# A change to a kernel

A Trainium2 kernel in raw Bass. Each change is traced through the code before it is run; then its result is given, and at the end why.

## The inputs

From the reference program:

~~~python
D_MODEL = 1024
BATCH = 1
SEQ = 256
DEPTH = 2
DEC_BATCH = 8
DEC_SEQ = 1
PAST_LEN = 2048
PAGE_SIZE = 128
GDN_HEAD_DIM = 128
GDN_HEADS = D_MODEL // GDN_HEAD_DIM
GDN_DK = GDN_HEAD_DIM
GDN_DV = GDN_HEAD_DIM
GDN_CONV = 4
GDN_CHUNK = 64
GDN_QK_W = GDN_HEADS * GDN_DK
GDN_V_W = GDN_HEADS * GDN_DV
GDN_CONV_CH = 2 * GDN_QK_W + GDN_V_W
GDN_IN_COLS = GDN_CONV_CH + GDN_V_W + 2 * GDN_HEADS
SC_WIDTH = 3
D_FF = ((8 * D_MODEL // 3) + 255) // 256 * 256
N_EXPERTS = 8
TOP_K = 2
D_FF_EXPERT = 7 * D_MODEL // 2
N_EVEN_LAYERS = (DEPTH + 1) // 2
N_ODD_LAYERS = DEPTH // 2
ALPHA = (2.0 * DEPTH) ** 0.25
BETA_INIT = (8.0 * DEPTH) ** -0.25
LN_EPS = 1e-5
NORM_EPS = 1e-6
kernel_name = 'hybrid_gdn_shortconv_moe_step'
_drawn_inputs = setup_inputs
def setup_inputs(seed: int = 0) -> dict:
    key = jax.random.key(seed)
    ks = jax.random.split(key, 24)
    nrm = lambda k, shape, s: jax.random.normal(k, shape, jnp.float32) * s
    dt = jnp.exp(jax.random.uniform(ks[9], (N_EVEN_LAYERS, GDN_HEADS), jnp.float32,
                                    minval=math.log(1e-3), maxval=math.log(1e-1)))
    return {
        'x_prompt': nrm(ks[0], (BATCH, SEQ, D_MODEL), 1.0),
        'x_sample': nrm(ks[1], (DEC_BATCH, DEC_SEQ, D_MODEL), 1.0),
        'state_gdn_S': nrm(ks[2], (N_EVEN_LAYERS, DEC_BATCH, GDN_HEADS, GDN_DK, GDN_DV), 0.1),
        'state_gdn_conv': nrm(ks[3], (N_EVEN_LAYERS, DEC_BATCH, GDN_CONV - 1, GDN_CONV_CH), 1.0),
        'state_sconv': nrm(ks[4], (N_ODD_LAYERS, DEC_BATCH, SC_WIDTH - 1, D_MODEL), 1.0),
        'ln_g': 1.0 + nrm(ks[5], (DEPTH, 2, D_MODEL), 0.02),
        'ln_b': nrm(ks[6], (DEPTH, 2, D_MODEL), 0.02),
        'gdn_w_in': nrm(ks[7], (N_EVEN_LAYERS, D_MODEL, GDN_IN_COLS), D_MODEL ** -0.5),
        'gdn_conv_w': nrm(ks[8], (N_EVEN_LAYERS, GDN_CONV, GDN_CONV_CH), GDN_CONV ** -0.5),
        'gdn_a_log': jnp.log(jax.random.uniform(ks[10], (N_EVEN_LAYERS, GDN_HEADS), jnp.float32,
                                                minval=1.0, maxval=16.0)),
        'gdn_dt_bias': dt + jnp.log(-jnp.expm1(-dt)),
        'gdn_norm_w': 1.0 + nrm(ks[11], (N_EVEN_LAYERS, GDN_DV), 0.02),
        'gdn_w_out': nrm(ks[12], (N_EVEN_LAYERS, GDN_V_W, D_MODEL), GDN_V_W ** -0.5 * BETA_INIT),
        'sc_w_in': nrm(ks[13], (N_ODD_LAYERS, D_MODEL, 3 * D_MODEL), D_MODEL ** -0.5),
        'sc_conv_w': nrm(ks[14], (N_ODD_LAYERS, SC_WIDTH, D_MODEL), SC_WIDTH ** -0.5),
        'sc_w_out': nrm(ks[15], (N_ODD_LAYERS, D_MODEL, D_MODEL), D_MODEL ** -0.5 * BETA_INIT),
        'ffn_w_gu': nrm(ks[16], (N_EVEN_LAYERS, D_MODEL, 2 * D_FF), D_MODEL ** -0.5),
        'ffn_w_down': nrm(ks[17], (N_EVEN_LAYERS, D_FF, D_MODEL), D_FF ** -0.5 * BETA_INIT),
        'moe_w_router': nrm(ks[18], (N_ODD_LAYERS, D_MODEL, N_EXPERTS), D_MODEL ** -0.5),
        'moe_w_gu': nrm(ks[19], (N_ODD_LAYERS, N_EXPERTS, D_MODEL, 2 * D_FF_EXPERT), D_MODEL ** -0.5),
        'moe_w_down': nrm(ks[20], (N_ODD_LAYERS, N_EXPERTS, D_FF_EXPERT, D_MODEL),
                          D_FF_EXPERT ** -0.5 * BETA_INIT),
    }
def setup_inputs(seed=0):
    import zlib
    import numpy as np
    out = dict(_drawn_inputs(seed))
    spreads = {}
    factors = {'gdn_norm_w': 7.139}
    for name, (base, spread) in spreads.items():
        noise = np.random.default_rng([zlib.crc32(name.encode()), seed]).standard_normal(out[name].shape)
        drawn = base * np.exp(spread * noise) if base else spread * noise
        out[name] = __import__('jax').numpy.asarray(drawn.astype(out[name].dtype))
    for name, factor in factors.items():
        out[name] = (out[name] * factor).astype(out[name].dtype)
    return out
~~~

## The kernel

This version passes the check below. Parts that the changes do not touch are left out, as marked.

~~~python
import concourse.bass as bass
from concourse import mybir
from contextlib import ExitStack
import math
D = 1024
KT = D // 128
NP, NS = 256, 8
N = NP + NS
HEADS = 8
CH = 128
NCH = NP // CH
LEVELS = 7
TAPS = 4
QKV = 3 * D
QT = QKV // 128
SCW = 3
FF = 2816
FT = FF // 128
EX = 8
FE = 3584
ALPHA = 4.0 ** 0.25
LN_EPS, NORM_EPS = 1e-5, 1e-6
SLOT = 2048
RAW, SPLIT = 7, 3
UNITS = FE // 512
EXPERT_SLOTS = 6 * UNITS
CAP = 128
TILES = -(-N // CAP)
# ... lines 29 to 34 left out
MOE0 = SCO0 + D // 256
WORDS = 53184
class Steps:
    def __init__(self, engine, semaphore, base=0):
        self.engine, self.semaphore, self.base, self.count = engine, semaphore, base, 0
    def __call__(self, instruction):
        instruction.then_inc(self.semaphore, 1)
        self.count += 1
        return instruction
    def wait(self):
        self.engine.wait_ge(self.semaphore, self.base + self.count)
def hybrid_step(nc, x_prompt, x_sample, state_gdn_S, state_gdn_conv, state_sconv, ln_g, ln_b, gdn_w_in,
# ... lines 47 to 50 left out
    ALU = mybir.AluOpType
    ACT = mybir.ActivationFunctionType
    X = mybir.AxisListType.X
    with ExitStack() as ctx:
        base = -(-nc.sbuf_base // 32) * 32
        ctx.enter_context(nc.sbuf_tensor("arena", [128, WORDS], F32))
        cursor = [base]
        def place(name, shape, dtype=F32, at=None):
            size = 4 * math.prod(shape[1:])
            size += -size % 32
            offset = cursor[0] if at is None else at
            if at is None:
                cursor[0] += size
            assert offset + size <= base + WORDS * 4, (name, offset + size - base)
            return nc.alloc_sbuf_tensor_at(name, shape, dtype, offset=offset)
        def sem(name):
            return ctx.enter_context(nc.semaphore(name))
# ... lines 68 to 70 left out
        ident = place("ident", [128, 128])
# ... lines 72 to 75 left out
        vecs = place("vecs", [128, KT, 27])
# ... lines 77 to 89 left out
        region = cursor[0]
# ... lines 91 to 93 left out
        T = place("T", [128, NCH, HEADS, CH])
# ... lines 95 to 98 left out
        TT = place("TT", [128, NCH, HEADS, CH])
        DM = place("DM", [128, NCH, HEADS, CH])
        a_at = cursor[0]
        AT = place("AT", [128, NCH, HEADS, CH])
        u_at = cursor[0]
        U = place("U", [128, 4, TAPS - 1 + N])
# ... lines 105 to 130 left out
        S = place("S", [128, HEADS, 128], at=u_at)
        gate_rows = nc.dram_tensor("gate_rows", [2, HEADS, NP], F32).ap()
        delta_rows = nc.dram_tensor("delta_rows", [HEADS, NS, 128], F32).ap()
# ... lines 134 to 154 left out
        xn = place("xn", [128, 3, D], at=region)
        acc = place("acc", [128, 3, D], at=region + 12 * D)
# ... lines 157 to 164 left out
        JOBS = EX * TILES
# ... lines 166 to 172 left out
        before = place("before", [128, EX, EX], at=tab_at + 2016)
# ... lines 174 to 177 left out
        flag = place("flag", [128, 8], at=tab_at + 2400)
# ... lines 179 to 189 left out
        gbw = place("gbw", [128, KT, 2, EX], at=tab_at + 3200)
        sgb = place("sgb", [128, 2, EX], at=tab_at + 3712)
        nmr = place("nmr", [128, 3], at=tab_at + 3776)
        seat_i = place("seat_i", [128, CAP], I32, at=tab_at + 3808)
        seat = place("seat", [128, CAP], at=tab_at + 4320)
        onehot = place("onehot", [128, 3, CAP], at=region + 24 * D)
        xf = place("xf", [128, KT, CAP], at=region + 28 * D)
        vec2_g = place("vec2_g", [128, D], at=region + 52 * D)
        vec2_b = place("vec2_b", [128, D], at=region + 56 * D)
        vec_g = place("vec_g", [128, D], at=region + 66 * D)
        vec_b = place("vec_b", [128, D], at=region + 70 * D)
        xgh = place("xgh", [128, KT, CAP], F32R, at=xs_at)
        xgl = place("xgl", [128, KT, CAP], F32R, at=xs_at + 4 * D)
        rows_b = place("rows_b", [128, 3, D], at=base + 2 * 4 * SLOT)
        zeros = place("zeros", [128, 256], at=zeros_at)
        tok = nc.dram_tensor("tok", [JOBS + 2, CAP, D], F32).ap()
        tok_rows = tok.rearrange("j p d -> (j p) d")
        bank = [ctx.enter_context(nc.psum_tensor(f"bank{i}", [128, 512], F32)) for i in range(8)]
        def heads(b):
            return bank[b][:, :].rearrange("p (h i) -> p h i", h=4)
        raw_in = [sem(f"raw_in{i}") for i in range(RAW)]
# ... lines 211 to 247 left out
        sgb_psum, nmr_ready, onehot_ready, xf_ready = (
            sem("sgb_psum"), sem("nmr_ready"), sem("onehot_ready"), sem("xf_ready"))
        logit_psum, top_ready, ex_ready, sel_ready, rank_psum, tiles_ready, xn_psum, xn_ready = (
            sem("logit_psum"), sem("top_ready"), sem("ex_ready"), sem("sel_ready"), sem("rank_psum"),
            sem("tiles_ready"), sem("xn_psum"), sem("xn_ready"))
        rows_ready, zero_out, scattered, xrow_in, xg_psum, xgh_ready, xgl_ready, acc_ready = (
            sem("rows_ready"), sem("zero_out"), sem("scattered"), sem("xrow_in"), sem("xg_psum"), sem("xgh_ready"),
            sem("xgl_ready"), sem("acc_ready"))
        y_last = sem("y_last")
        sgx_ready, hx_ready, ht_psum, hth_ready, htl_ready, y_sb, y_stored, a_in = (
            sem("sgx_ready"), sem("hx_ready"), sem("ht_psum"), sem("hth_ready"), sem("htl_ready"), sem("y_sb"),
            sem("y_stored"), sem("a_in"))
        b_in = [sem(f"b_in{i}") for i in range(3)]
        vec_in, var_ready, log_ready, rstd_ready, y_ready, y_out = (
            sem("vec_in"), sem("var_ready"), sem("log_ready"), sem("rstd_ready"), sem("y_ready"), sem("y_out"))
        def cols(w, at, n=256):
            return w[:, at:at + n].rearrange("(k p) f -> p k f", p=128)
# ... lines 265 to 274 left out
        def unit_first(u):
            return 0 if u == 0 else 4 + 6 * (u - 1)
        def down_first(u):
            return 8 + 6 * u if u < UNITS - 1 else EXPERT_SLOTS - 2
        def load(eng, n, src, before=0):
            r = n % RAW
            dst = raw[:, r, :].rearrange("p (k f) -> p k f", k=src.shape[1])
            if not isinstance(before, int) or n >= RAW:
                eng.wait_ge(slot_used, before + (n - RAW + 1))
            eng.dma_start(dst, src).then_inc(raw_in[r], 16)
        def split_high(eng, n, before=0, rounds=0):
            eng.wait_ge(raw_in[n % RAW], rounds + 16 * (n // RAW + 1))
            if n >= SPLIT:
                eng.wait_ge(slot_used, before + (n - SPLIT + 1))
            eng.activation(high[:, n % SPLIT, :], raw[:, n % RAW, :], ACT.Copy).then_inc(high_ready, 1)
        def split_low(eng, n, before=0):
            eng.wait_ge(high_ready, before + (n + 1))
            eng.tensor_tensor(low[:, n % RAW, :], raw[:, n % RAW, :], high[:, n % SPLIT, :].bitcast(F32),
                              ALU.subtract).then_inc(low_ready, 1)
# ... lines 294 to 310 left out
        def row_bank(tt, h):
            return 4 + tt if h == 0 else (0, 1, 7)[tt]
        def order(s, c, g):
            return 4 * (s - 1) + 2 * c + g + 1
        def halves(block, s, second):
            return block.rearrange("p h (n t r) -> p h n t r", t=2, r=1 << s)[:, :, :, second, :]
        def packed(b, part, s):
            return bank[b][:, 256 * part:256 * part + 256].rearrange("p (h n r) -> p h n r", h=4, r=1 << s)
        lns = [(0, 1), (1, 2), (2, None), (3, None)]
        def ln_row(l):
            return l, 4 + l
# ... lines 322 to 334 left out
                    def gate_up(u):
                        for w in range(2):
                            for kh in range(2):
                                n = MOE0 + unit_first(u) + 2 * w + kh
                                at = w * FE + 512 * u
                                load(sp_, n, moe_w_gu[0, bass.ds(e, 1), 512 * kh:512 * kh + 512, at:at + 512]
                                     .rearrange("a (k p) f -> p (a k) f", p=128), before=done)
                    def down(u):
                        for kh in range(2):
                            n = MOE0 + down_first(u) + kh
                            at = 512 * u + 256 * kh
                            load(sp_, n, moe_w_down[0, bass.ds(e, 1), at:at + 256, :]
                                 .rearrange("a (k p) f -> p (a k) f", p=128), before=done)
# ... lines 348 to 376 left out
        def _(pool):
# ... lines 378 to 433 left out
            def load_state(h):
                pool.dma_start(s0f[:, h % 2, :, :], state_gdn_S[0, :, h].rearrange("b k v -> k b v")).then_inc(sf_in[h % 2], 16)
                pool.dma_start(dB[:, h % 2, :, :], delta_rows[h:h + 1].to_broadcast([128, NS, 128])).then_inc(sf_in[h % 2], 16)
            load_state(0)
            load_state(1)
# ... lines 439 to 452 left out
            for l, at in ((0, vec2_g), (1, vec_g)):
                pool.dma_start(at[:, :], ln_g[1, l:l + 1, :].to_broadcast([128, D])).then_inc(vec_in, 16)
            for l, at in ((0, vec2_b), (1, vec_b)):
                pool.dma_start(at[:, :], ln_b[1, l:l + 1, :].to_broadcast([128, D])).then_inc(vec_in, 16)
            for a in range(2):
                ins = pool.tensor_tensor(gbw[:, :, a, :], wr[:, :, :], vecs[:, :, 4 * a + 2:4 * a + 3].to_broadcast([128, KT, EX]),
                                         ALU.mult)
            ins.then_inc(const_ready, 1)
            pool.wait_ge(stail_sb, 2)
            pool.dma_start(sconv_prompt[0, 0, :, :], stail_nat[0:2, :]).then_inc(stail_out, 16)
# ... lines 463 to 480 left out
            pool.tensor_copy(ebase[:, :], ebase_i[:, :]).then_inc(const_ready, 1)
            pool.wait_ge(slot_used, MOE0)
            pool.memset(ysb[:, 0:512], 0.0).then_inc(y_sb, 1)
            pool.memset(ysb[:, 512:1024], 0.0).then_inc(y_sb, 1)
            pool.wait_ge(y_sb, 2)
            pool.wait_ge(xn_ready, 6)
            pool.wait_ge(xg_psum, 2)
            pool.wait_ge(vec_in, 64)
            step(pool.tensor_tensor(xn[:, :, :], xn[:, :, :], vec2_g[:, :].rearrange("p (o d) -> p o d", o=1)
                                    .to_broadcast([128, 3, D]), ALU.mult))
            step.wait()
            step(pool.tensor_tensor(xn[:, :, :], xn[:, :, :], vec2_b[:, :].rearrange("p (o d) -> p o d", o=1)
                                    .to_broadcast([128, 3, D]), ALU.add))
            step.wait()
            pool.wait_ge(rows_ready, 1)
            pool.wait_ge(zero_out, 16 * (JOBS + 2))
            for c in range(2):
                for tt in range(3):
                    n_tok = 128 if tt < 2 else NS
                    pool.indirect_dma_start(
                        out=tok_rows, out_offset=bass.IndirectOffsetOnAxis(ap=row_i[0:n_tok, c, tt:tt + 1], axis=0),
                        in_=xn[0:n_tok, tt, :], in_offset=None).then_inc(scattered, 16)
            pool.tensor_scalar(acc[:, :, :], xn[:, :, :], ALPHA, None, ALU.mult).then_inc(acc_ready, 1)
            pool.wait_ge(scattered, 96)
            pool.wait_ge(tiles_ready, 1)
            final = pool.value_load(rounds_i[0:1, 1:2], min_val=EX - 1, max_val=JOBS - 1)
            def gather_rows(c, tt, to, semaphore):
                n_tok = 128 if tt < 2 else NS
                pool.indirect_dma_start(
                    out=to[0:n_tok, tt, :], out_offset=None, in_=tok_rows,
                    in_offset=bass.IndirectOffsetOnAxis(ap=row_i[0:n_tok, c, tt:tt + 1], axis=0)).then_inc(semaphore, 16)
            pool.wait_ge(y_stored, final * 16 + 16)
            step(pool.tensor_tensor(flag[:, 3:4], flag[:, 0:1], flag[:, 1:2], ALU.add))
            step.wait()
            for tt in (2, 0, 1):
                gather_rows(0, tt, rows_a, a_in)
            pool.wait_ge(y_last, 16)
            for tt in (2, 0, 1):
                gather_rows(1, tt, rows_b, b_in[tt])
            pool.wait_ge(y_out, 48)
            pool.wait_ge(hist_out, 48)
            pool.wait_ge(tail_out, 32)
            for i in range(2):
# ... lines 524 to 526 left out
        def _(act):
# ... lines 528 to 542 left out
            for k in range(KT):
                act.wait_ge(xT_psum, k + 1)
                act.activation(xh[:, k, :], bank[k][:, 0:N], ACT.Copy).then_inc(xh_ready, 1)
            for n in range(SPLIT):
                split_high(act, n)
            act.wait_ge(nat_T, 3)
            for i in range(2):
                act.activation(taps[:, 12 * i:12 * i + 12, :],
                               bank[4 + i][:, 0:336].rearrange("p (t c) -> p t c", c=28), ACT.Copy).then_inc(taps_ready, 1)
            act.activation(vecs[:, :, :], bank[6][:, 0:216].rearrange("p (t c) -> p t c", c=27), ACT.Copy)\
                .then_inc(taps_ready, 1)
# ... lines 554 to 563 left out
            for n in range(OUT0):
                act.wait_ge(slot_used, n + 1)
                for t in range(2):
                    f = 2 * n + t
                    src = bank[2 * (n % 2) + t][:, 0:N]
                    if f < QT:
                        if f >= 4:
                            act.wait_ge(conv_done, f - 3)
                        act.activation(U[:, f % 4, TAPS - 1:], src, ACT.Copy).then_inc(proj_out, 1)
                    else:
                        act.activation(zgate[:, f - QT, :], src, ACT.Copy).then_inc(proj_out, 1)
                split_high(act, n + SPLIT)
                for t in range(2):
# ... lines 577 to 657 left out
            def values(c):
                for g in range(2):
                    act.wait_ge(vn_psum, 2 * c + g + 1)
                    act.activation(P1[:, c, 4 * g:4 * g + 4, :], heads(g), ACT.Copy).then_inc(vn_ready, 1)
            def out_squares(c):
                for g in range(2):
                    act.wait_ge(o_psum, 2 * c + g + 1)
                    act.activation(T[:, c, 4 * g:4 * g + 4, :], heads(4 - 2 * c + g), ACT.Square).then_inc(osq_ready, 1)
            def out_inverse(c):
                for g in range(2):
                    act.wait_ge(osq_psum, 2 * c + g + 2)
                    act.activation(T[:, c, 4 * g:4 * g + 4, :], heads(6 + g), ACT.Ln, scale=1.0 / 128,
                                   bias=eps[:, 0:1]).then_inc(osq_log, 1)
                for g in range(2):
                    act.wait_ge(osq_log, 2 * c + g + 2)
                    act.activation(T[:, c, 4 * g:4 * g + 4, :], T[:, c, 4 * g:4 * g + 4, :], ACT.Exp, scale=-0.5).then_inc(osq_inv, 1)
            def out_high(i, hs, cs):
                act.wait_ge(on_ready, i)
                act.activation(xh[:, hs, cs], qkv[:, 16 + hs.start:16 + hs.stop, cs], ACT.Copy).then_inc(xh_ready, 1)
# ... lines 677 to 691 left out
            def layer_norm(l, split):
# ... lines 693 to 708 left out
                if split:
                    act.wait_ge(x_new, 8 * l + 8)
                    act.activation(xh[:, KT - 1, :], xres[:, KT - 1, :], ACT.Copy).then_inc(xh_ready, 1)
            layer_norm(0, True)
            act.wait_ge(hist_out, 48)
            for i in range(FF // 256):
                n = GU0 + 2 * i
                if i < 3:
                    for t in range(2):
                        act.wait_ge(tail_psum, 2 * i + t + 1)
                        act.activation(tail_nat[:, 1024 * i + 512 * t:1024 * i + 512 * t + 512],
                                       bank[4 * (i % 2) + 2 + t][0:11, :], ACT.Copy).then_inc(tail_sb, 1)
                act.wait_ge(slot_used, n + 1)
                for t in range(2):
# ... lines 723 to 726 left out
                for t in range(2):
                    act.wait_ge(h_ready, 2 * i + t + 1)
                    act.activation(hh[:, 2 * i + t, :], hf[:, 2 * (i % 2) + t, :], ACT.Copy).then_inc(hh_ready, 1)
                split_high(act, n + 1 + SPLIT)
                if 1 <= i <= HEADS:
                    h = i - 1
                    act.wait_ge(sf_in[h % 2], 32 * (h // 2 + 1))
                    for b in range(NS):
                        ins = act.activation(dB[:, h % 2, b, :], dB[:, h % 2, b, :], ACT.Copy, scale=kS[:, h, b:b + 1])
                    ins.then_inc(outer_ready, 1)
            for n in range(DOWN0, SCI0):
                act.wait_ge(slot_used, n + 1)
                split_high(act, n + SPLIT)
            layer_norm(1, True)
            for i in range(D // 256):
                n = SCI0 + 2 * i
                act.wait_ge(slot_used, n + 1)
                for t in range(2):
                    if i >= 2:
                        act.wait_ge(u_ready, 2 * (i - 2) + t + 1)
                    act.activation(cc[:, 2 * (i % 2) + t, :], bank[4 * (i % 2) + t][:, 0:N], ACT.Copy).then_inc(c_copied, 1)
                split_high(act, n + SPLIT)
                act.wait_ge(slot_used, n + 2)
                split_high(act, n + 1 + SPLIT)
            for i in range(D // 256):
                n = SCI0 + 2 * D // 256 + i
                for t in range(2):
                    act.wait_ge(sy_ready, 2 * i + t + 1)
                    act.activation(yh[:, 2 * i + t, :], sy[:, 2 * (i % 2) + t, :], ACT.Copy).then_inc(yh_ready, 1)
                split_high(act, n + SPLIT)
            for i in range(2):
                act.wait_ge(stail_psum, i + 1)
                act.activation(stail_nat[:, 512 * i:512 * i + 512], bank[4 + i][0:10, :], ACT.Copy).then_inc(stail_sb, 1)
            for n in range(SCO0, MOE0):
                act.wait_ge(slot_used, n + 1)
                split_high(act, n + SPLIT)
            act.preload_act_table_set("natural_log")
            act.wait_ge(var_ready, 1)
            act.activation(rstd_n[:, :], moments[:, :, 1], ACT.Ln, bias=eps[:, 1:2]).then_inc(log_ready, 1)
            act.wait_ge(log_ready, 1)
            act.activation(rstd_n[:, :], rstd_n[:, :], ACT.Exp, scale=-0.5).then_inc(rstd_ready, 1)
            act.wait_ge(nmr_ready, 1)
            act.wait_ge(const_ready, 8)
            for h in range(2):
                for tt in range(3):
                    p = 128 if tt < 2 else NS
                    act.activation(xn[0:p, tt, 512 * h:512 * h + 512], bank[row_bank(tt, h)][0:p, :], ACT.Identity,
                                   scale=rstd_n[0:p, tt:tt + 1], bias=nmr[0:p, tt:tt + 1]).then_inc(xn_ready, 1)
            act.wait_ge(top_ready, 1)
            act.activation(gates[:, :, :], gates[:, :, :], ACT.Exp).then_inc(ex_ready, 1)
            def gathered(jobs):
                for g in range(2):
                    act.wait_ge(xg_psum, jobs * 2 + (g + 1))
                    act.activation(xgh[:, 4 * g:4 * g + 4, :], heads(2 + g), ACT.Copy).then_inc(xgh_ready, 1)
            for g in range(2):
                act.wait_ge(xf_ready, g + 1)
                act.activation(xgh[:, 4 * g:4 * g + 4, :], xf[:, 4 * g:4 * g + 4, :], ACT.Copy).then_inc(xgh_ready, 1)
            act.wait_ge(tiles_ready, 1)
            tiles = act.value_load(rounds_i[0:1, 0:1], min_val=1, max_val=TILES)
            with act.Fori(0, tiles) as t:
                with act.Fori(0, EX) as e:
                    job = t * EX + e
                    done, rounds = job * EXPERT_SLOTS, job * (16 * EXPERT_SLOTS // RAW)
                    units = job * UNITS
                    def hidden_T(u):
                        act.wait_ge(ht_psum, units + (u + 1))
                        act.activation(hth[:, u % 2, :], bank[6 + u % 2][:, :], ACT.Copy).then_inc(hth_ready, 1)
                    for i in range(EXPERT_SLOTS):
                        for u in range(UNITS):
                            if i == unit_first(u) + 1:
                                act.wait_ge(slot_used, done + (MOE0 + i + 1))
                                act.activation(sgx[:, u % 2, :], bank[2 * (u % 2)][:, :], ACT.Silu).then_inc(sgx_ready, 1)
                                if u:
# ... lines 800 to 803 left out
                        if i == EXPERT_SLOTS - 1:
                            act.wait_ge(slot_used, done + (MOE0 + i + 1))
                            act.wait_ge(y_stored, job * 16 + 16)
                            act.activation(ysb[:, 0:512], bank[4][:, :], ACT.Copy).then_inc(y_sb, 1)
                        split_high(act, MOE0 + i + SPLIT, done, rounds)
            act.preload_act_table_set("natural_log")
# ... lines 810 to 814 left out
        def _(dve):
            step = Steps(dve, dve_step)
            for k in range(KT):
                dve.wait_ge(xh_ready, k + 1)
                step(dve.tensor_copy(xres[:, k, :], bank[k][:, 0:N]))
                dve.tensor_tensor(xl[:, k, :], bank[k][:, 0:N], xh[:, k, :].bitcast(F32), ALU.subtract).then_inc(xl_ready, 1)
            for n in range(SPLIT):
                split_low(dve, n)
# ... lines 823 to 837 left out
            def normalise(g):
                dve.wait_ge(sq_inv, g + 1)
                v = qkv[:, 4 * g:4 * g + 4, 0:NP]
                if g < 2:
                    dve.scalar_tensor_tensor(v, v, 128 ** -0.5, squares[:, :, :], ALU.mult, ALU.mult).then_inc(qk_ready, 1)
                else:
                    dve.tensor_tensor(v, v, squares[:, :, :], ALU.mult).then_inc(qk_ready, 1)
# ... lines 845 to 859 left out
            def decay_exponent(c):
                for h in range(HEADS):
                    ins = dve.tensor_scalar(DM[:, c, h, :], gB[:, h, CH * c:CH * c + CH], gcol[:, c, 0, h:h + 1], 0.0,
                                            ALU.subtract, ALU.min)
                ins.then_inc(d_ready, 1)
            def decay_masks(c):
                dve.wait_ge(e_ready, c + 1)
                step(dve.tensor_tensor(DM[:, c, :, :], DM[:, c, :, :],
                                       upper[:, :].rearrange("p (o i) -> p o i", o=1).to_broadcast([128, 8, CH]), ALU.mult))
                step.wait()
                step(dve.tensor_tensor(AT[:, c, :, :], DM[:, c, :, :], bB[:, :, CH * c:CH * c + CH], ALU.mult))
            def key_products(k):
                hs = slice(4 * k, 4 * k + 4)
                dve.wait_ge(kk_psum, k + 1)
                step.wait()
                for c in range(NCH):
                    dve.tensor_tensor(AT[:, c, hs, :], heads(4 + 2 * k + c), AT[:, c, hs, :], ALU.mult).then_inc(at_ready, 1)
            def query_products(k):
                hs = slice(4 * k, 4 * k + 4)
                dve.wait_ge(qkp_psum, k + 1)
                for c in range(NCH):
                    dve.tensor_tensor(DM[:, c, hs, :], heads(4 + 2 * k + c), DM[:, c, hs, :], ALU.mult).then_inc(qkm_ready, 1)
# ... lines 882 to 996 left out
            def out_scaled(c, g, i):
                hs, cs = slice(4 * g, 4 * g + 4), slice(CH * c, CH * c + CH)
                dve.wait_ge(osq_inv, 2 * c + g + 2)
                step(dve.tensor_tensor(T[:, c, hs, :], T[:, c, hs, :], zgate[:, hs, cs], ALU.mult))
                step.wait()
                dve.tensor_tensor(qkv[:, 16 + 4 * g:20 + 4 * g, cs], heads(4 - 2 * c + g), T[:, c, hs, :], ALU.mult).then_inc(on_ready, 1)
            def out_low(i, hs, cs):
                dve.wait_ge(xh_ready, 8 + i)
                dve.tensor_tensor(xl[:, hs, cs], qkv[:, 16 + hs.start:16 + hs.stop, cs], xh[:, hs, cs].bitcast(F32),
                                  ALU.subtract).then_inc(xl_ready, 1)
# ... lines 1007 to 1024 left out
            def add_residual(d, b):
                dve.scalar_tensor_tensor(xres[:, d, :], xres[:, d, :], ALPHA, bank[b][:, 0:N], ALU.mult, ALU.add)\
                    .then_inc(res_ready, 1)
# ... lines 1028 to 1130 left out
            def row_stats(h):
                for tt in range(3):
                    p = 128 if tt < 2 else NS
                    dve.wait_ge(xn_psum, 3 * h + tt + 1)
                    step(dve.bn_stats(stats[0:p, tt, h, :], bank[row_bank(tt, h)][0:p, :]))
            for n in range(SCO0, MOE0):
# ... lines 1137 to 1141 left out
                if n == SCO0:
                    dve.wait_ge(sgb_psum, 1)
                    step(dve.tensor_copy(sgb[:, :, :], bank[7][:, 0:16].rearrange("p (a e) -> p a e", a=2)))
                if n == SCO0 + 2:
# ... lines 1146 to 1149 left out
            for tt in range(3):
                p = 128 if tt < 2 else NS
                ins = dve.bn_aggr(moments[0:p, tt, :], stats[0:p, tt, :, :].rearrange("p g s -> p (g s)"))
            ins.then_inc(var_ready, 1)
            dve.wait_ge(var_ready, 1)
            dve.wait_ge(rstd_ready, 1)
# ... lines 1156 to 1173 left out
            dve.tensor_tensor(gates[:, :, :], logits[:, :, :], top[:, :].rearrange("p (t o) -> p t o", o=1)
                              .to_broadcast([128, 3, EX]), ALU.subtract).then_inc(top_ready, 1)
            for tt in range(3):
                step(dve.tensor_tensor(cmp_eq[:, tt, :, :], cmp_eq[:, tt, :, :], before[:, :, :], ALU.mult))
            step.wait()
            step(dve.tensor_tensor(cmp_gt[:, :, :, :], cmp_gt[:, :, :, :], cmp_eq[:, :, :, :], ALU.add))
            step.wait()
            step(dve.tensor_reduce(rank[:, :, :], cmp_gt[:, :, :, :], X, ALU.add))
            step.wait()
            step(dve.tensor_scalar(sel[:, :, :], rank[:, :, :], 1.5, None, ALU.is_lt))
            step.wait()
            dve.tensor_tensor(sel[:, :, :], sel[:, :, :], valid[:, :, :], ALU.mult).then_inc(sel_ready, 1)
            dve.wait_ge(rank_psum, 1)
            step(dve.tensor_tensor(rank[:, :, :], bank[3][:, 0:24].rearrange("p (t e) -> p t e", t=3),
                                   ebase[:, :].rearrange("p (o e) -> p o e", o=1).to_broadcast([128, 3, EX]), ALU.add))
            for k in range(1, TILES):
                step(dve.tensor_scalar(over[:, k - 1, :, :], bank[3][:, 0:24].rearrange("p (t e) -> p t e", t=3),
                                       CAP * k + 0.5, CAP * (EX - 1.0), ALU.is_gt, ALU.mult))
            step(dve.tensor_reduce(most[:, 0:1], bank[3][:, 24:32], X, ALU.max))
# ... lines 1193 to 1199 left out
            for tt in range(3):
                ins = dve.tensor_scalar(onehot[:, tt, :], seat[:, :], last_at[:, tt, 0:1], None, ALU.is_equal)
            ins.then_inc(onehot_ready, 1)
            step(dve.tensor_tensor(first_at[:, :, :], first_at[:, :, :], last_at[:, :, :], ALU.add))
            step(dve.tensor_reduce(row_f[:, 1, :], last_at[:, :, :], X, ALU.max))
            step.wait()
            step(dve.tensor_reduce(row_f[:, 0, :], first_at[:, :, :], X, ALU.min))
            step.wait()
            dve.tensor_scalar(row_i[:, :, :], row_f[:, :, :], -1.0, None, ALU.add).then_inc(rows_ready, 1)
            step(dve.tensor_scalar(most[:, 1:2], most[:, 0:1], float(CAP), 1.0, ALU.is_gt, ALU.add))
            step(dve.tensor_scalar(most[:, 2:3], most[:, 0:1], float(2 * CAP), None, ALU.is_gt))
# ... lines 1211 to 1232 left out
                step(dve.tensor_tensor(at[:, :, :], at[:, :, :], gates[:, :, :], ALU.mult))
            step.wait()
            for c, at in enumerate((first_at, last_at)):
                step(dve.tensor_reduce(gate_ab[:, c, :], at[:, :, :], X, ALU.add))
            def gathered(jobs):
                for g in range(2):
                    dve.wait_ge(xgh_ready, jobs * 2 + (g + 1))
                    dve.tensor_tensor(xgl[:, 4 * g:4 * g + 4, :], heads(2 + g), xgh[:, 4 * g:4 * g + 4, :].bitcast(F32),
                                      ALU.subtract).then_inc(xgl_ready, 1)
            for g in range(2):
                dve.wait_ge(xg_psum, g + 1)
                for d in range(4 * g, 4 * g + 4):
                    ins = dve.tensor_scalar(xf[:, d, :], heads(2 + g)[:, d % 4, :], vecs[:, d, 2:3], vecs[:, d, 6:7], ALU.mult, ALU.add)
                ins.then_inc(xf_ready, 1)
            split_low(dve, MOE0 + SPLIT - 1)
            for g in range(2):
                dve.wait_ge(xgh_ready, g + 1)
                dve.tensor_tensor(xgl[:, 4 * g:4 * g + 4, :], xf[:, 4 * g:4 * g + 4, :], xgh[:, 4 * g:4 * g + 4, :].bitcast(F32),
                                  ALU.subtract).then_inc(xgl_ready, 1)
            tiles = dve.value_load(rounds_i[0:1, 0:1], min_val=1, max_val=TILES)
            with dve.Fori(0, tiles) as t:
                with dve.Fori(0, EX) as e:
                    job = t * EX + e
                    done, units = job * EXPERT_SLOTS, job * UNITS
                    def hidden_T(u):
                        dve.wait_ge(hth_ready, units + (u + 1))
                        dve.tensor_tensor(htl[:, u % 2, :], bank[6 + u % 2][:, :], hth[:, u % 2, :].bitcast(F32),
                                          ALU.subtract).then_inc(htl_ready, 1)
                    for i in range(EXPERT_SLOTS):
                        for u in range(UNITS):
                            if i == unit_first(u) + 1 and u:
                                hidden_T(u - 1)
                            if i == unit_first(u) + 3:
                                dve.wait_ge(slot_used, done + (MOE0 + i + 1))
                                dve.wait_ge(sgx_ready, units + (u + 1))
                                dve.tensor_tensor(hx[:, u % 2, :], sgx[:, u % 2, :], bank[2 * (u % 2) + 1][:, :],
# ... lines 1269 to 1272 left out
                        if i == EXPERT_SLOTS - 1:
                            dve.wait_ge(slot_used, done + (MOE0 + i + 1))
                            dve.wait_ge(y_stored, job * 16 + 16)
                            dve.tensor_copy(ysb[:, 512:1024], bank[5][:, :]).then_inc(y_sb, 1)
                        split_low(dve, MOE0 + i + SPLIT, done)
            dve.wait_ge(a_in, 48)
            dve.wait_ge(acc_ready, 1)
            for tt in (2, 0, 1):
                p = 128 if tt < 2 else NS
                step(dve.scalar_tensor_tensor(acc[0:p, tt, :], rows_a[0:p, tt, :], gate_ab[0:p, 0, tt:tt + 1],
                                              acc[0:p, tt, :], ALU.mult, ALU.add))
            for tt in (2, 0, 1):
                p = 128 if tt < 2 else NS
# ... lines 1286 to 1294 left out
                if tt == 1:
                    ins.then_inc(var_ready, 1)
                else:
                    step(ins)
            step.wait()
            dve.wait_ge(var_ready, 2)
            dve.wait_ge(vec_in, 64)
            for tt in (2, 0, 1):
                step(dve.scalar_tensor_tensor(acc[:, tt, :], acc[:, tt, :], moments[:, tt, 0:1], vec_g[:, :],
# ... lines 1304 to 1308 left out
                                         ALU.mult, ALU.add).then_inc(y_ready, 1)
        @block.tensor
        def _(pe):
            pe.wait_ge(const_ready, 5)
            pe.wait_ge(x_in, 32)
            idn = ident[:, :]
            for k in range(KT):
                ks = slice(128 * k, 128 * k + 128)
                for c in range(2):
                    pe.transpose(bank[k][:, 128 * c:128 * c + 128], xnat[:, c, ks], idn)
                pe.transpose(bank[k][:, NP:N], xsnat[:, ks], ident[0:8, 0:8]).then_inc(xT_psum, 1)
            pe.wait_ge(nat_in, 16 * 9)
            for i in range(2):
# ... lines 1322 to 1338 left out
            def square_sums(g):
                pe.wait_ge(sq_ready, g + 1)
                if g >= 2:
                    pe.wait_ge(sq_log, 2 * g - 2)
                for i in range(2):
                    pe.matmul(bank[4 + 2 * (g % 2) + i][:, :], ones[:, :], squares[:, 2 * i:2 * i + 2, :].rearrange("p t i -> p (t i)"),
                              start=True, stop=True).then_inc(sq_psum, 1)
            def decode(b):
                pe.wait_ge(s0_in[b % 3], 16 * (b // 3 + 1))
                for h in range(HEADS):
                    at = N + 2 * (HEADS * b + h)
                    last = pe.matmul(bank[2][:, at:at + 2], s0[:, b % 3, h, :], qkv[:, h:h + 9:8, NP + b], start=True, stop=True)
                last.then_inc(dec_psum, 1)
            def products(k, f):
                for c in range(NCH):
                    cs = slice(CH * c, CH * c + CH)
                    for h in range(4 * k, 4 * k + 4):
                        last = pe.matmul(heads(4 + 2 * k + c)[:, h % 4, :], qkv[:, 8 + h, cs], qkv[:, f + h, cs], start=True, stop=True)
                return last
# ... lines 1358 to 1414 left out
            def natural(c, f):
                cs = slice(CH * c, CH * c + CH)
                for g in range(2):
                    for h in range(4):
                        last = pe.transpose(heads(4 * c + 2 + g)[:, h, :], qkv[:, f + 4 * g + h, cs], idn)
                    last.then_inc(nat_psum, 1)
# ... lines 1421 to 1457 left out
            def values(c):
                for g in range(2):
                    if c:
                        pe.wait_ge(r_ready, g + 1)
                    else:
                        pe.wait_ge(nat_ready, 4 + 2)
                    pe.wait_ge(t_ready, order(LEVELS - 1, c, g))
                    for h in range(4 * g, 4 * g + 4):
                        last = pe.matmul(heads(g)[:, h % 4, :], TT[:, c, h, :], Vn[:, c, h, :], start=True, stop=True)
                    last.then_inc(vn_psum, 1)
            def state(c, b):
                for g in range(2):
                    for h in range(4 * g, 4 * g + 4):
                        last = pe.matmul(heads(b + g)[:, h % 4, :], Kn[:, c, h, :], P1[:, c, h, :], start=True, stop=True)
                    last.then_inc(s_psum, 1)
            def out_sums(c):
                for g in range(2):
                    pe.wait_ge(osq_ready, 2 * c + g + 2)
                    if c:
                        pe.wait_ge(osq_log, g + 2)
                    pe.matmul(bank[6 + g][:, :], ones[:, :], T[:, c, 4 * g:4 * g + 4, :].rearrange("p h i -> p (h i)"),
                              start=True, stop=True).then_inc(osq_psum, 1)
# ... lines 1480 to 1507 left out
            def out_arrives(k):
                if k % 2 == 0:
                    pe.wait_ge(xh_ready, 8 + 4 + k // 2 + 1)
                    pe.wait_ge(xl_ready, 8 + 4 + k // 2 + 1)
# ... lines 1512 to 1515 left out
            def layer_norm(l):
                for k in range(KT):
                    if l < 3:
                        pe.wait_ge(res_ready, 8 * l + k + 1)
                    last = pe.matmul(bank[4][:, 0:N], ones[:, :], xres[:, k, :], start=k == 0, stop=k == KT - 1)
                last.then_inc(mean_psum, 1)
                for k in range(KT):
                    pe.wait_ge(lnsq_ready, 8 * l + k + 1)
                    last = pe.matmul(bank[5][:, 0:N], ones[:, :], lnsq[:, k, :], start=k == 0, stop=k == KT - 1)
                last.then_inc(var_psum, 1)
# ... lines 1526 to 1579 left out
            for k in range(KT):
                last = pe.matmul(bank[7][:, 0:16], ones[:, :], gbw[:, k, :, :].rearrange("p a e -> p (a e)"),
                                 start=k == 0, stop=k == KT - 1)
            last.then_inc(sgb_psum, 1)
            def row_tiles(k):
                h = k // 4
                for tt in range(3):
                    n_tok = 128 if tt < 2 else NS
                    for q in (k, k + 1):
                        last = pe.transpose(bank[row_bank(tt, h)][0:n_tok, 128 * (q % 4):128 * (q % 4) + 128],
                                            xres[:, q, 128 * tt:128 * tt + n_tok], idn)
                    if k % 4 == 2:
                        last.then_inc(xn_psum, 1)
# ... lines 1593 to 1606 left out
            for tt in range(3):
                n_tok = 128 if tt < 2 else NS
                for k in range(KT):
                    last = pe.matmul(bank[2][0:n_tok, 8 * tt:8 * tt + 8], xres[:, k, 128 * tt:128 * tt + n_tok], gbw[:, k, 0, :],
                                     start=k == 0, stop=k == KT - 1)
            last.then_inc(logit_psum, 1)
            pe.wait_ge(sel_ready, 1)
            for tt in range(4):
                for s in range(min(tt + 1, 3)):
                    last = pe.matmul(bank[3][:, 8 * tt:8 * tt + 8], upper[:, :] if s == tt else ones[:, :], sel[:, s, :],
                                     start=s == 0, stop=s == min(tt, 2))
            last.then_inc(rank_psum, 1)
            def transpose_rows(jobs):
                pe.wait_ge(xrow_in, jobs * 16)
                for g in range(2):
                    for d in range(4):
                        ds = slice(512 * g + 128 * d, 512 * g + 128 * d + 128)
                        last = pe.transpose(heads(2 + g)[:, d, :], xrow[:, ds], idn)
                    last.then_inc(xg_psum, 1)
            pe.wait_ge(xn_ready, 6)
            pe.wait_ge(onehot_ready, 1)
            for g in range(2):
                for d in range(4 * g, 4 * g + 4):
                    for tt in range(3):
                        n_tok = 128 if tt < 2 else NS
                        last = pe.matmul(heads(2 + g)[:, d % 4, :], xn[0:n_tok, tt, 128 * d:128 * d + 128], onehot[0:n_tok, tt, :],
                                         start=tt == 0, stop=tt == 2)
                last.then_inc(xg_psum, 1)
            pe.wait_ge(tiles_ready, 1)
            tiles = pe.value_load(rounds_i[0:1, 0:1], min_val=1, max_val=TILES)
            with pe.Fori(0, tiles) as t:
                with pe.Fori(0, EX) as e:
                    job = t * EX + e
                    done, units = job * EXPERT_SLOTS, job * UNITS
                    def gate_or_up(u, w):
# ... lines 1642 to 1656 left out
                    def transpose_hidden(u):
                        pe.wait_ge(hx_ready, units + (u + 1))
                        if u >= 2:
                            pe.wait_ge(htl_ready, units + (u - 1))
                        for q in range(4):
                            last = pe.transpose(bank[6 + u % 2][:, 128 * q:128 * q + 128], hx[:, u % 2, 128 * q:128 * q + 128], idn)
                        last.then_inc(ht_psum, 1)
                    def down(u):
                        pe.wait_ge(hth_ready, units + (u + 1))
                        pe.wait_ge(htl_ready, units + (u + 1))
                        if u == 0:
                            pe.wait_ge(y_sb, job * 2 + 2)
                        for kh in range(2):
                            n = MOE0 + down_first(u) + kh
# ... lines 1671 to 1685 left out
                            last.then_inc(slot_used, 1)
                    pe.wait_ge(xgh_ready, job * 2 + 2)
                    pe.wait_ge(xgl_ready, job * 2 + 2)
                    for u in range(UNITS):
                        gate_or_up(u, 0)
# ... lines 1691 to 1698 left out
_INS = ['x_prompt', 'x_sample', 'state_gdn_S', 'state_gdn_conv', 'state_sconv', 'ln_g', 'ln_b', 'gdn_w_in',
        'gdn_conv_w', 'gdn_a_log', 'gdn_dt_bias', 'gdn_norm_w', 'gdn_w_out', 'sc_w_in', 'sc_conv_w', 'sc_w_out',
        'ffn_w_gu', 'ffn_w_down', 'moe_w_router', 'moe_w_gu', 'moe_w_down']
_OUTS = [(1, 256, 1024), (8, 1, 1024), (1, 1, 8, 128, 128), (1, 8, 8, 128, 128), (1, 1, 3, 3072), (1, 8, 3, 3072),
         (1, 1, 2, 1024), (1, 8, 2, 1024)]
def kernel(**inputs):
# ... lines 1705 to 1710 left out
    for name in _INS:
        a = _np.ascontiguousarray(inputs[name])
        arrays[f"in_{name}_dram"] = a
        args.append(nc.dram_tensor(f"in_{name}_dram", a.shape, _mybir.dt.from_np(a.dtype), kind="ExternalInput").ap())
    for i, shape in enumerate(_OUTS):
        args.append(nc.dram_tensor(f"out_{i}_dram", shape, _mybir.dt.float32, kind="ExternalOutput").ap())
# ... lines 1717 to 1720 left out
~~~

## The check

Each version is built for the chip and then run in the instruction-level simulator with its race detector on. The run must end, and the outputs must be finite and agree with the reference within bounds. A version can fail by a data race, a semaphore race, a deadlock, NaN or inf, wrong values, a read of memory that it has not written, or a refusal by the build. The simulator fills memory that was never written with NaN and refuses most reads of bytes that still belong to an earlier tile.

## Change 1, to the kernel above

~~~diff
--- before.py
+++ after.py
@@ -193,7 +193,7 @@
         seat_i = place("seat_i", [128, CAP], I32, at=tab_at + 3808)
         seat = place("seat", [128, CAP], at=tab_at + 4320)
         onehot = place("onehot", [128, 3, CAP], at=region + 24 * D)
-        xf = place("xf", [128, KT, CAP], at=region + 28 * D)
+        xf = place("xf", [128, KT, CAP], at=region + 74 * D)
         vec2_g = place("vec2_g", [128, D], at=region + 52 * D)
         vec2_b = place("vec2_b", [128, D], at=region + 56 * D)
         vec_g = place("vec_g", [128, D], at=region + 66 * D)
@@ -484,14 +484,6 @@
             pool.memset(ysb[:, 512:1024], 0.0).then_inc(y_sb, 1)
             pool.wait_ge(y_sb, 2)
             pool.wait_ge(xn_ready, 6)
-            pool.wait_ge(xg_psum, 2)
-            pool.wait_ge(vec_in, 64)
-            step(pool.tensor_tensor(xn[:, :, :], xn[:, :, :], vec2_g[:, :].rearrange("p (o d) -> p o d", o=1)
-                                    .to_broadcast([128, 3, D]), ALU.mult))
-            step.wait()
-            step(pool.tensor_tensor(xn[:, :, :], xn[:, :, :], vec2_b[:, :].rearrange("p (o d) -> p o d", o=1)
-                                    .to_broadcast([128, 3, D]), ALU.add))
-            step.wait()
             pool.wait_ge(rows_ready, 1)
             pool.wait_ge(zero_out, 16 * (JOBS + 2))
             for c in range(2):
@@ -500,7 +492,6 @@
                     pool.indirect_dma_start(
                         out=tok_rows, out_offset=bass.IndirectOffsetOnAxis(ap=row_i[0:n_tok, c, tt:tt + 1], axis=0),
                         in_=xn[0:n_tok, tt, :], in_offset=None).then_inc(scattered, 16)
-            pool.tensor_scalar(acc[:, :, :], xn[:, :, :], ALPHA, None, ALU.mult).then_inc(acc_ready, 1)
             pool.wait_ge(scattered, 96)
             pool.wait_ge(tiles_ready, 1)
             final = pool.value_load(rounds_i[0:1, 1:2], min_val=EX - 1, max_val=JOBS - 1)
@@ -514,6 +505,9 @@
             step.wait()
             for tt in (2, 0, 1):
                 gather_rows(0, tt, rows_a, a_in)
+            pool.wait_ge(y_sb, final * 2 + 4)
+            step(pool.tensor_tensor(flag[:, 3:4], flag[:, 0:1], flag[:, 1:2], ALU.add))
+            step.wait()
             pool.wait_ge(y_last, 16)
             for tt in (2, 0, 1):
                 gather_rows(1, tt, rows_b, b_in[tt])
@@ -767,8 +761,8 @@
             act.activation(rstd_n[:, :], rstd_n[:, :], ACT.Exp, scale=-0.5).then_inc(rstd_ready, 1)
             act.wait_ge(nmr_ready, 1)
             act.wait_ge(const_ready, 8)
-            for h in range(2):
-                for tt in range(3):
+            for tt in range(3):
+                for h in range(2):
                     p = 128 if tt < 2 else NS
                     act.activation(xn[0:p, tt, 512 * h:512 * h + 512], bank[row_bank(tt, h)][0:p, :], ACT.Identity,
                                    scale=rstd_n[0:p, tt:tt + 1], bias=nmr[0:p, tt:tt + 1]).then_inc(xn_ready, 1)
@@ -776,11 +770,9 @@
             act.activation(gates[:, :, :], gates[:, :, :], ACT.Exp).then_inc(ex_ready, 1)
             def gathered(jobs):
                 for g in range(2):
-                    act.wait_ge(xg_psum, jobs * 2 + (g + 1))
-                    act.activation(xgh[:, 4 * g:4 * g + 4, :], heads(2 + g), ACT.Copy).then_inc(xgh_ready, 1)
-            for g in range(2):
-                act.wait_ge(xf_ready, g + 1)
-                act.activation(xgh[:, 4 * g:4 * g + 4, :], xf[:, 4 * g:4 * g + 4, :], ACT.Copy).then_inc(xgh_ready, 1)
+                    act.wait_ge(xf_ready, jobs * 2 + (g + 1))
+                    act.activation(xgh[:, 4 * g:4 * g + 4, :], xf[:, 4 * g:4 * g + 4, :], ACT.Copy).then_inc(xgh_ready, 1)
+            gathered(0)
             act.wait_ge(tiles_ready, 1)
             tiles = act.value_load(rounds_i[0:1, 0:1], min_val=1, max_val=TILES)
             with act.Fori(0, tiles) as t:
@@ -1183,6 +1175,9 @@
             step(dve.tensor_scalar(sel[:, :, :], rank[:, :, :], 1.5, None, ALU.is_lt))
             step.wait()
             dve.tensor_tensor(sel[:, :, :], sel[:, :, :], valid[:, :, :], ALU.mult).then_inc(sel_ready, 1)
+            split_low(dve, MOE0 + SPLIT - 1)
+            dve.wait_ge(xn_ready, 6)
+            dve.wait_ge(vec_in, 64)
             dve.wait_ge(rank_psum, 1)
             step(dve.tensor_tensor(rank[:, :, :], bank[3][:, 0:24].rearrange("p (t e) -> p t e", t=3),
                                    ebase[:, :].rearrange("p (o e) -> p o e", o=1).to_broadcast([128, 3, EX]), ALU.add))
@@ -1236,19 +1231,21 @@
                 step(dve.tensor_reduce(gate_ab[:, c, :], at[:, :, :], X, ALU.add))
             def gathered(jobs):
                 for g in range(2):
+                    dve.wait_ge(xg_psum, jobs * 2 + (g + 1))
+                    for d in range(4 * g, 4 * g + 4):
+                        ins = dve.tensor_scalar(xf[:, d, :], heads(2 + g)[:, d % 4, :], vecs[:, d, 2:3], vecs[:, d, 6:7],
+                                                ALU.mult, ALU.add)
+                    ins.then_inc(xf_ready, 1)
+                for g in range(2):
                     dve.wait_ge(xgh_ready, jobs * 2 + (g + 1))
-                    dve.tensor_tensor(xgl[:, 4 * g:4 * g + 4, :], heads(2 + g), xgh[:, 4 * g:4 * g + 4, :].bitcast(F32),
+                    dve.tensor_tensor(xgl[:, 4 * g:4 * g + 4, :], xf[:, 4 * g:4 * g + 4, :], xgh[:, 4 * g:4 * g + 4, :].bitcast(F32),
                                       ALU.subtract).then_inc(xgl_ready, 1)
-            for g in range(2):
-                dve.wait_ge(xg_psum, g + 1)
-                for d in range(4 * g, 4 * g + 4):
-                    ins = dve.tensor_scalar(xf[:, d, :], heads(2 + g)[:, d % 4, :], vecs[:, d, 2:3], vecs[:, d, 6:7], ALU.mult, ALU.add)
-                ins.then_inc(xf_ready, 1)
-            split_low(dve, MOE0 + SPLIT - 1)
-            for g in range(2):
-                dve.wait_ge(xgh_ready, g + 1)
-                dve.tensor_tensor(xgl[:, 4 * g:4 * g + 4, :], xf[:, 4 * g:4 * g + 4, :], xgh[:, 4 * g:4 * g + 4, :].bitcast(F32),
-                                  ALU.subtract).then_inc(xgl_ready, 1)
+            gathered(0)
+            for tt in range(3):
+                step(dve.scalar_tensor_tensor(acc[:, tt, :], xn[:, tt, :], ALPHA, vec2_g[:, :], ALU.mult, ALU.mult))
+            step.wait()
+            for tt in range(3):
+                step(dve.scalar_tensor_tensor(acc[:, tt, :], vec2_b[:, :], ALPHA, acc[:, tt, :], ALU.mult, ALU.add))
             tiles = dve.value_load(rounds_i[0:1, 0:1], min_val=1, max_val=TILES)
             with dve.Fori(0, tiles) as t:
                 with dve.Fori(0, EX) as e:
@@ -1276,7 +1273,7 @@
                             dve.tensor_copy(ysb[:, 512:1024], bank[5][:, :]).then_inc(y_sb, 1)
                         split_low(dve, MOE0 + i + SPLIT, done)
             dve.wait_ge(a_in, 48)
-            dve.wait_ge(acc_ready, 1)
+            step.wait()
             for tt in (2, 0, 1):
                 p = 128 if tt < 2 else NS
                 step(dve.scalar_tensor_tensor(acc[0:p, tt, :], rows_a[0:p, tt, :], gate_ab[0:p, 0, tt:tt + 1],
@@ -1312,6 +1309,9 @@
             pe.wait_ge(const_ready, 5)
             pe.wait_ge(x_in, 32)
             idn = ident[:, :]
+            def keep_running(count, b):
+                for i in range(count):
+                    pe.transpose(bank[b][:, 128 * (i % 4):128 * (i % 4) + 128], ident[:, :], idn)
             for k in range(KT):
                 ks = slice(128 * k, 128 * k + 128)
                 for c in range(2):
@@ -1610,12 +1610,15 @@
                     last = pe.matmul(bank[2][0:n_tok, 8 * tt:8 * tt + 8], xres[:, k, 128 * tt:128 * tt + n_tok], gbw[:, k, 0, :],
                                      start=k == 0, stop=k == KT - 1)
             last.then_inc(logit_psum, 1)
+            keep_running(24, 3)
             pe.wait_ge(sel_ready, 1)
             for tt in range(4):
                 for s in range(min(tt + 1, 3)):
                     last = pe.matmul(bank[3][:, 8 * tt:8 * tt + 8], upper[:, :] if s == tt else ones[:, :], sel[:, s, :],
                                      start=s == 0, stop=s == min(tt, 2))
             last.then_inc(rank_psum, 1)
+            pe.wait_ge(xn_ready, 6)
+            keep_running(12, 6)
             def transpose_rows(jobs):
                 pe.wait_ge(xrow_in, jobs * 16)
                 for g in range(2):
@@ -1632,6 +1635,7 @@
                         last = pe.matmul(heads(2 + g)[:, d % 4, :], xn[0:n_tok, tt, 128 * d:128 * d + 128], onehot[0:n_tok, tt, :],
                                          start=tt == 0, stop=tt == 2)
                 last.then_inc(xg_psum, 1)
+            keep_running(20, 6)
             pe.wait_ge(tiles_ready, 1)
             tiles = pe.value_load(rounds_i[0:1, 0:1], min_val=1, max_val=TILES)
             with pe.Fori(0, tiles) as t:
~~~

### Trace

**Step 1. The hunks.**
- `xf` moves from `region + 28 * D` to `region + 74 * D`; size 8*128*4 = 4096 bytes.
- Pool loses its waits on `xg_psum` 2 and `vec_in` 64, the gain and bias over `xn`, two `step` waits, and the `acc` product with `acc_ready`. It gains a wait on `y_sb` and a second `flag` write before the `rows_b` gathers.
- ScalarE: the `xn` loop has tt outside h; `gathered` waits `xf_ready` and reads `xf`.
- VectorE: `split_low(MOE0 + SPLIT - 1)` moves up, with waits on `xn_ready` 6 and `vec_in` 64; `gathered` makes `xf`; six new instructions build `acc`; the wait on `acc_ready` becomes `step.wait()`.
- TensorE: `keep_running` writes bank 3 (24 transposes) and bank 6 (12 and 20).

**Step 2. Address of xf.** `vec_b` covers 70D to 74D bytes past `region`; `xf` covers 74D to 78D. It touches none of xn (0 to 12D), acc (12D to 24D), onehot (24D to 25.5D), vec2_g and vec2_b (52D to 60D), vec_g and vec_b (66D to 74D). The bases `xs_at`, `tab_at`, `zeros_at` and the placement of `xrow` are left out, as is the value of `region`, so neither the total nor every alias can be formed. The move itself fits the longer life of `xf`, which is now written once per job.

**Step 3. Arithmetic of the routed rows.** Is the layer norm gain lost when the scatter sends raw `xn`? ScalarE writes `xn` as scale*x + nmr, without gain. Job 0 takes it through the onehot matmul, then `xf = heads*vecs[:,d,2] + vecs[:,d,6]`. Job 1 reads `tok` rows into `xrow`, transposes them to `heads(2 + g)`, and the new `gathered` applies the same two columns. Gain and bias are therefore applied once on both paths. Padding rows of zeros become the bias, finite, and the scatter indices never name their results.

**Step 4. acc.** Old: ALPHA*(xn*g + b). New: first `(xn*ALPHA)*vec2_g`, then `(vec2_b*ALPHA) + acc`. Equal up to rounding. Operands are SBUF fp32 tensors [128, 1024], all at partition 0, so no cross-quadrant pair of inputs arises. The second pass reads what the first wrote; `step.wait()` stands between. The final accumulation reads `acc` after `dve.wait_ge(a_in, 48)` and `step.wait()`, whose count includes the three additions. Printed loop code makes no `step` call, so the Python count matches the semaphore.

**Step 5. Who wrote what acc reads?** `xn`: VectorE waits `xn_ready` 6, the sum of six ScalarE increments. `vec2_g`, `vec2_b`: four DMAs give 64, and the wait is for 64. Rows 8 to 127 of tile 2 were also read by the removed Pool product over `xn[:, :, :]`; no new bytes are read there. The scatter also reads `xn` at this time, but these two reads of `xn` in SBUF need no order. Former contents of the acc area: VectorE starts after `xg_psum`, which TensorE signals behind all its dense work, and after `xn_ready`, which follows `const_ready` 8 from Pool. The old Pool wait on `zero_out` is not carried over; it would matter only if `zeros_at` lay within acc, and that address is left out.

**Step 6. Removed Pool waits.** The scatter needs `xn` complete, `row_i`, and zeroed `tok`. Those are `xn_ready` 6, `rows_ready` 1 and `zero_out` 16*(JOBS+2), all kept. The wait on `xg_psum` protected TensorE's read of `xn` from Pool's in-place writing, which is gone. `vec_in` is no longer read by Pool. `acc_ready` keeps no printed user.

**Step 7. xf_ready counts.** Job 0: VectorE waits `xg_psum` 1, four writes, `xf_ready` 1; then 2. ScalarE waits 1, 2 and copies, `xgh_ready` 1, 2. VectorE waits those and writes `xgl`. Job 1: waits 3, 4 throughout. A last job j: 2j+1, 2j+2. One producer per semaphore, so no wait can be met by another increment. Can VectorE overwrite `xf` under ScalarE's read? It has already waited `xgh_ready` 2 before job 1. The RAW of `xf` on VectorE passes through ScalarE's completed wait on `xf_ready`. TensorE starts the next job only after `xgh_ready` and `xgl_ready`, both behind VectorE's reads of banks 2 and 3, so those banks are not rewritten early. `xgh` for the next job is written after `xf_ready`, hence after `xg_psum`, as before.

**Step 8. A cycle between ScalarE and VectorE?** ScalarE now needs VectorE to reach `gathered` too. Before the loop, ScalarE's earlier work has supplied `ex_ready` and all the high parts up to MOE0 + 2, so VectorE gets there. In the loop, the calls sit in the left-out lines beside `hidden_T`. If both stand at the same i, before `split_high` and `split_low` of that i, VectorE needs only high parts already made. The printed lines do not show a mismatch.

**Step 9. Moved split_low.** n = MOE0 + 2 waits `high_ready` MOE0 + 3. ScalarE issued that in its loop to MOE0 − 1, with n + SPLIT = MOE0 + 2, before the norm. The order of VectorE's low parts is unchanged. VectorE then waits `xn_ready`; ScalarE's `xn` needs `nmr_ready` and `const_ready`, both made earlier. Neither waits on `sel_ready` or `rank_psum`. This closes.

**Step 10. keep_running.** Column ranges 0 to 511 fill exactly one bank; fp32 input, fp32 PSUM output. Bank 3, 24 transposes: issued behind the logit matmuls over every `xres` tile, hence behind the residual reads that made `xres`. `row_bank` uses 4, 5, 6, 0, 1, 7, and logits are in bank 2, so nobody reads bank 3 now. The rank matmuls use start at s == 0, overwriting. Bank 6, 12 transposes: its readers are `bn_stats` and ScalarE's `xn` copy for tile 2; `pe.wait_ge(xn_ready, 6)` covers both, since the copy follows the statistics. Bank 6, 20 more: hidden transposes come later on the same queue, and `hidden_T` reads wait for `ht_psum`.

**Step 11. y_sb wait.** Pool memsets give 2, each job 2: after job `final` the total is 2 + 2(final + 1) = 2*final + 4. It is the final total, so it is reachable and only complete work meets it. ysb of the last job follows the last matmuls, so `rows_b` over weight slots 2 and 3 comes after them. The second `flag` write follows the first through `step.wait()`.

**Step 12. xn order.** Six increments in either order, and every printed wait is for 6.

**Step 13. Weighing.** No fault is found. The riskiest new access is the 12 transposes into bank 6, closed by `pe.wait_ge(xn_ready, 6)`; the residual doubt lies in unseen aliases of `xf` at 74D, of the vec2 tiles against `xrow`, and in the unseen places of the `gathered` calls. The forecast is a pass.

Verdict before the run: it passes the check (chance of passing: 77 in 100).

### Result

The version passed the check. It also gave the right result on a Trainium2 chip.

## Why change 1 passed

A near version failed with a data race:

~~~text
PsumBankConflict: PSUM bank conflict (core 0): Activation READ(bank6) and the earlier PE WRITE(bank6) both use PSUM bank 6, partitions 0-31, and nothing orders them: the earlier instruction is PE instruction #4038 and engine Activation is only synchronized with PE instructions through #3996.
Prior Instruction I-8116 :  PE Matmult out=[dt.float32@bank6_set+128:[[512, 128], [1, 128]]] in=[dt.float32@ident_52_set:[[128, 128], [1, 128]], dt.float32@ident_52_set:[[128, 128], [1, 128]]] start_tensor_calc=True stop_tensor_calc=True is_transpose=True tile_size=(128, 128) tile_position=(0, 0) 
[cut]
~~~

From that version to this one:

~~~diff
--- before.py
+++ after.py
@@ -1611,6 +1611,5 @@
                                      start=k == 0, stop=k == KT - 1)
             last.then_inc(logit_psum, 1)
-            pe.wait_ge(sgb_psum, 1)
-            keep_running(24, 6)
+            keep_running(24, 3)
             pe.wait_ge(sel_ready, 1)
             for tt in range(4):
~~~

The easiest place to break is the added filler on TensorE. `row_bank(2, 0)` is bank 6, so ScalarE reads it when it copies tile 2 into `xn`. TensorE may overwrite that bank only afterwards.

Here the first filler, `keep_running(24, 3)`, uses bank 3. `row_bank` gives only 4, 5, 6, 0, 1 and 7, and the logits are in bank 2. The printed readers of bank 3 that follow this point come behind `rank_psum` or `xg_psum`, both raised later on TensorE. The bank 6 fillers come behind `pe.wait_ge(xn_ready, 6)`. That count includes both tile 2 copies. The bank's `bn_stats` readings are finished too, since `xn` needs `rstd_ready` and `nmr_ready`, which rest on them.

The near version had `pe.wait_ge(sgb_psum, 1)` and `keep_running(24, 6)` before `pe.wait_ge(sel_ready, 1)`. `sgb_psum` is raised by TensorE itself, so it says nothing about ScalarE. The message names the pair: a transpose of `ident` writing bank 6 at column 128, and an Activation read of bank 6 with no order between them. That the read is the tile 2 `xn` copy is likely; the message does not print it.

The deciding rule, no unordered access by two engines to one PSUM bank and quadrant, stands in the message and in the Trainium skill's page on PSUM.

The trace in hindsight. The forecast was right. Step 10 decided it: it lists the `row_bank` banks, finds bank 3 free, and closes bank 6 with `pe.wait_ge(xn_ready, 6)`, the order whose lack the near version's run reports. Recounted: `xf` at 74D to 78D, `y_sb` total 2*final + 4, six `xn_ready` increments, `xf_ready` 2j+1 and 2j+2, `high_ready` MOE0 + 3. Steps 2, 5 and 8 left doubts on left-out lines: aliases of `xf`, the `zeros_at` address, and where `gathered` is called. Step 11's "weight slots 2 and 3" also rests on unseen placement of `raw`. The pass, and the right result on the chip, settle these for the checked inputs.

To carry over. When filler transposes are added to keep TensorE busy, list every other engine that reads or writes the target PSUM bank around that point, and check that a wait behind which those accesses are finished, directly or through another engine's waits, and not merely one on a semaphore TensorE raises itself, precedes the filler, or that no such access is pending.
